# A change to a kernel

A Trainium2 kernel in raw Bass. Each change is traced through the code before it is run; then its result is given, and at the end why.

## The inputs

From the reference program:

~~~python
D_MODEL = 2048
BATCH = 1
SEQ = 256
DEPTH = 2
CHUNK = 64
EPS = 1e-6
D_MIX = D_MODEL
D_LRU = D_MIX // 2
LRU_BLOCKS = 16
LRU_BLOCK = D_LRU // LRU_BLOCKS
CONV_WIDTH = 4
LRU_C = 8.0
HEAD_DIM = 64
N_Q_HEADS = (D_MIX - D_LRU) // HEAD_DIM
N_KV_HEADS = 2
Q_PER_KV = N_Q_HEADS // N_KV_HEADS
Q_DIM = N_Q_HEADS * HEAD_DIM
KV_DIM = N_KV_HEADS * HEAD_DIM
IN_COLS = 2 * D_LRU + Q_DIM + 2 * KV_DIM
WINDOW = 128
WINDOW_CHUNKS = WINDOW // CHUNK
S5_GROUP = 16
S5_GROUPS = D_MODEL // S5_GROUP
S5_STATE = 64
D_FF = 4 * D_MODEL
N_EVEN = (DEPTH + 1) // 2
N_ODD = DEPTH // 2
NEG_INF = -1e30
kernel_name = "hybrid_rglru_swa_sink_s5_trunk"
~~~

The reference program's inputs, by name, type and shape:

~~~text
x: float32 [1, 256, 2048]
mix_norm_e: float32 [1, 2048]
w_in_e: float32 [1, 2048, 3328]
conv_w: float32 [1, 4, 1024]
conv_b: float32 [1, 1024]
lru_wa: float32 [1, 16, 64, 64]
lru_ba: float32 [1, 1024]
lru_wx: float32 [1, 16, 64, 64]
lru_bx: float32 [1, 1024]
lru_lambda: float32 [1, 1024]
q_gain: float32 [1, 64]
k_gain: float32 [1, 64]
sinks: float32 [1, 16]
w_out_e: float32 [1, 2048, 2048]
mix_norm_o: float32 [1, 2048]
s5_lam_re: float32 [1, 128, 64]
s5_lam_im: float32 [1, 128, 64]
s5_log_step: float32 [1, 128]
s5_b_re: float32 [1, 128, 64, 16]
s5_b_im: float32 [1, 128, 64, 16]
s5_c_re: float32 [1, 128, 16, 64]
s5_c_im: float32 [1, 128, 16, 64]
s5_d: float32 [1, 2048]
w_glu: float32 [1, 2048, 4096]
ffn_norm: float32 [2, 2048]
w_up: float32 [2, 2048, 8192]
w_down: float32 [2, 8192, 2048]
~~~

## The kernel

This version passes the check below. Parts that the changes do not touch are left out, as marked.

~~~python
from contextlib import ExitStack, contextmanager
import math
import concourse.bass as bass
from concourse import mybir
F32 = mybir.dt.float32
F32R = mybir.dt.float32r
ACT = mybir.ActivationFunctionType
ALU = mybir.AluOpType
AX = mybir.AxisListType
P = 128
D = 2048
L = 256
KC = D // P
EPS = 1e-6
DL = D // 2
LC = DL // P
NKV = 2
NH = 2 * LC + NKV
HD = 64
CH = 64
NCH = L // CH
QKV0 = 2 * DL
LRU_C = 8.0
FF = 4 * D
QTR = FF // D
UK = 4
NU = KC // UK
TW = 2 * P
NT = 64
TPC = 4
SH = 16
CT = 4
NC4 = L // CT
NSLOT = 6
S_IN, S_OUT, S_DIR, S_COS, S_SIN, S_ALL = 0, 512, 1024, 1280, 1536, 2048
TWO_PI_INV = 1.0 / (2.0 * math.pi)
MAGIC = 1.5 * 2.0 ** 23
PI_HI = 6.28125
PI_MID = 0.0019350051879882812
PI_LO = 2.0 * math.pi - PI_HI - PI_MID
# ... lines 41 to 47 stand in the diff
P_GT = P_XB + 4
P_OUT = P_GT + 4
P_MLP0 = P_OUT + 8
P_GLU = P_MLP0 + 16 * QTR
P_MLP1 = P_GLU + 16
SLOT_SUM, SLOT_WIDE, SLOT_Q = 1, 4, 5
ATT0 = 6
GATE0 = ATT0 + 2 * LC
G_MIX0, G_MIX1, G_FF0, G_FF1, C_D, C_CW, C_CB = 0, 16, 32, 48, 64, 80, 112
N_PCOL = 120
C_BA, C_BX, C_LAM, C_QG, C_KG = 0, 8, 16, 24, 25
N_PCOL2 = 26
N_PAR = 20
class Tally:
    def __init__(self, sem, value=0):
        self.sem, self.start, self.count, self.seen = sem, value, 0, 0
    @property
    def value(self):
        return self.start + self.count
    def skip(self, n):
        self.count += n
        self.seen += n
    def inc(self, ins):
        ins.then_inc(self.sem, 1)
        self.skip(1)
    def wait(self, eng, n=1):
        self.skip(n)
        eng.wait_ge(self.sem, self.value)
    def again(self, eng):
        eng.wait_ge(self.sem, self.value)
@contextmanager
def trips(eng, n, *per_trip):
    entry = [t.value for t, _ in per_trip]
    seen = [t.seen for t, _ in per_trip]
    with eng.Fori(0, n) as i:
        for (t, k), at in zip(per_trip, entry):
            t.start, t.count = at + i * k, 0
        yield i
        for (t, k), was in zip(per_trip, seen):
            assert t.seen - was == k, (t.sem, t.seen - was, k)
    for (t, k), at, was in zip(per_trip, entry, seen):
        t.start, t.count, t.seen = at + n * k, 0, was + n * k
def trunk_kernel(nc, x, mix_norm_e, w_in_e, conv_w, conv_b, lru_wa, lru_ba, lru_wx, lru_bx, lru_lambda,
                 q_gain, k_gain, sinks, w_out_e, mix_norm_o, s5_lam_re, s5_lam_im, s5_log_step,
                 s5_b_re, s5_b_im, s5_c_re, s5_c_im, s5_d, w_glu, ffn_norm, w_up, w_down, out):
    w_in, w_out, w_gl = w_in_e[0], w_out_e[0], w_glu[0]
    ctx = ExitStack()
    with ctx:
        def sb(name, shape, dt=F32, on=ctx):
            return on.enter_context(nc.sbuf_tensor(name, shape, dt))
        def sem(name):
            return ctx.enter_context(nc.semaphore(name))
# ... lines 100 to 129 left out
        with ExitStack() as o:
            us = sb("us", [P, KC, TPC, NC4], on=o)
            ab = sb("ab", [P, 2, 2, TPC, 2, NC4], on=o)
            zb = sb("zb", [P, 2, TPC, 2, NC4], on=o)
            pp = sb("pp", [P, 2, 2, TPC, 2, NC4 + 1], on=o)
            yb = sb("yb", [P, 2, TPC, NC4], on=o)
            yt = sb("yt", [P, 4, L], on=o)
            uc = sb("uc", [P, 2, 2, CT, NC4], on=o)
            rss = sb("rss", [P, NC4], on=o)
# ... lines 139 to 206 left out
        u_loaded = [sem(f"u_loaded{s}") for s in range(2)]
# ... lines 208 to 238 left out
        conv_done = sem("conv_done")
        gates_mm = sem("gates_mm")
        gates_sg = sem("gates_sg")
        lru_u = sem("lru_u")
        lru_sq = sem("lru_sq")
        lru_a = sem("lru_a")
        lru_m2 = sem("lru_m2")
        lru_m = sem("lru_m")
        lru_h = sem("lru_h")
        lru_y = sem("lru_y")
        qk_sq = sem("qk_sq")
        qk_sum = sem("qk_sum")
        qk_var = sem("qk_var")
        qk_root = sem("qk_root")
        qk_norm = sem("qk_norm")
        qk_wide = sem("qk_wide")
        q_normed = sem("q_normed")
        kd_ready = sem("kd_ready")
        v_t = sem("v_t")
        v_ready = sem("v_ready")
        scored = sem("scored")
        maxed = sem("maxed")
        expd = sem("expd")
        probs = sem("probs")
        p_t = sem("p_t")
        p_copied = sem("p_copied")
        att_o = sem("att_o")
        d_zero = sem("d_zero")
        d_loaded = sem("d_loaded")
        ct_mm = sem("ct_mm")
        ct_ready = sem("ct_ready")
        bp_ready = sem("bp_ready")
        cti_ident = sem("cti_ident")
        win_ready = sem("win_ready")
        kd1_ready = sem("kd1_ready")
        k_mm = sem("k_mm")
        kx_ready = sem("kx_ready")
        wout_ready = sem("wout_ready")
        uc_ready = sem("uc_ready")
        pp_zero = sem("pp_zero")
        last_squares = sem("last_squares")
        half_done = sem("half_done")
        half_crossed = sem("half_crossed")
        half_read = sem("half_read")
        half_final = sem("half_final")
        x_turned = sem("x_turned")
# ... lines 285 to 290 stand in the diff
        s5_rho = sem("s5_rho")
        s5_g = sem("s5_g")
        s5_p = sem("s5_p")
        s5_sum = sem("s5_sum")
        s5_y = sem("s5_y")
        s5_ge = sem("s5_ge")
        s5_hi = sem("s5_hi")
        zeroed = sem("zeroed")
        block = ctx.enter_context(nc.Block())
        braw = bc[:, 0].rearrange("p k (j h) -> p k j h", h=SH)
        craw = bc[:, 1].rearrange("p k (c n) -> p k c n", c=KC)
        kshift = bc.rearrange("p w k (c n) -> p (w k) c n", c=KC)
        kdir = stg.rearrange("p b (c n) -> p (b c) n", n=TPC * HD)
        identg = ident.rearrange("p (t g h) -> p g t h", t=TPC, g=2)
        W = [s5w[:, k, :] for k in range(20)]
        step, a, hb, tmp, s2, c2, ac, ea, th = W[:9]
        lre, lim = lcol[:, 0, :], lcol[:, 1, :]
        em1, mask, t1, t2_, sinb, cosb, X, Y = W[9:17]
        cr, ci, n2 = coef[:, 0, :], coef[:, 1, :], W[19]
        S = [ls[:, k, :] for k in range(6)]
        def steps_of(c):
            return slice(TPC * c, TPC * c + TPC)
        def win_bank():
            return px[:, 0:2, 0:4 * (HD + SH)].rearrange("p b (t n) -> p b t n", t=2)
        def ct_bank():
            return px[:, 2, 0:2 * HD].rearrange("p (k n) -> p k n", k=2)
        def ct_of(c, k):
            return cti[:, c % 2, :, k * (HD + SH):k * (HD + SH) + SH]
        def v_bank(c):
            bank = ps[:, 1] if c % 2 and c < V_ALONE else px[:, 0]
            return bank.rearrange("p (t k n) -> p t k n", t=TPC, k=2)
        def y_bank():
            return px[:, 2, 0:L].rearrange("p (t n) -> p t n", t=TPC)
        def rho_bank():
            return px[:, 1, :].rearrange("p (t k n) -> p t k n", t=TPC, k=2)
        def g_bank():
            return px[:, 3, :].rearrange("p (t k n) -> p t k n", t=TPC, k=2)
        def glu_unit(u):
            s, h = divmod(u, 2)
            return s, (P_GLU + h) % 2
        def slot_of(c):
            n = c % NSLOT
            return slot[:, n, :] if n < 4 else slot_last[:, :] if n == 4 else slot_over_sums[:, :]
        def cos_of(c):
            return slot_of(c)[:, S_COS:S_SIN].rearrange("p (t n) -> p t n", t=TPC).unsqueeze(2)\
                .to_broadcast([P, TPC, 2, NC4])
        def sin_of(c):
            return slot_of(c)[:, S_SIN:S_ALL].rearrange("p (t k n) -> p t k n", t=TPC, k=2)
        root18 = pb[0:NH, 0].rearrange("p n q -> p (n q)")[:, 0:L]
        def out_unit(u):
            return (u // 2, 2 + u % 2) if u < 8 else (u % 4, (u - 8) // 4)
        def out_banks(p):
            b = 2 * ((P_OUT + p) % 2)
            return ps[:, b:b + 2, :] if p < 2 else px[:, 2 * (p - 2):2 * (p - 2) + 2, :]
        def squares_of(j, c):
            return pt[:, j % 2].rearrange("p n q -> p (n q)")[:, c * L:c * L + L]
        def wide_root(half):
            return px[:, half // 2, (half % 2) * L:(half % 2) * L + L]
# ... lines 349 to 355 stand in the diff
            return 4 + 41 * c // 15
        def wide(t, s):
            return t[:, s].rearrange("p (k a) n -> p k (a n)", k=2)
        def turned_x(b, h):
            return px[:, 2 * (b % 2) + h, :]
        def block_banks(g0, b):
            return 2 * ((g0 + b) % 2)
        def gain(col):
            return pcol[:, bass.ds(col, 1)]
        def double_pairs(eng, n_pairs, body, *per_pair, first=0, last=0):
            for j in range(first):
                body(j, j % 2)
            mid = (n_pairs - first - last) // 2
            if mid:
                with trips(eng, mid, *per_pair) as i:
                    body(i * 2 + first, 0)
                    body(i * 2 + (first + 1), 1)
            for j in range(n_pairs - last, n_pairs):
                body(j, j % 2)
        @block.sync
        def _(sp):
            def load_pair(g, wide, row0, col0, turn=0):
                for s in range(NU):
                    if not (isinstance(g, int) and g == 0):
                        sp.wait_ge(lo_split, (g - 1) * NU + (s + 1))
                    src = wide[bass.ds(row0 + (s + turn) % NU * UK * P, UK * P), bass.ds(col0, TW)]
                    sp.dma_start(raw[:, s], src.rearrange("(c p) n -> p c n", p=P)).then_inc(landed[s], 16)
            def load_block(g, src, row0, col0):
                for u in range(2 * NU):
                    sp.wait_ge(lo_split, (g - 1) * NU + (u + 1))
                    rows = src[bass.ds(row0 + u * 2 * P, 2 * P), bass.ds(col0, 512)]
                    sp.dma_start(wide(raw, u % NU), rows.rearrange("(c p) n -> p c n", p=P)).then_inc(landed[u % NU], 16)
            def load_mlp(g0, layer, quarters=QTR, blocks=False):
                with sp.Fori(0, quarters) as q:
                    with sp.Fori(0, 8) as j:
                        load_pair(q * 16 + j + g0, w_up[layer], 0, q * D + j * TW)
                    if blocks:
                        with sp.Fori(0, 4) as b:
                            load_block(q * 16 + b * 2 + (g0 + 8), w_down[layer], q * D, b * 512)
                    else:
                        with sp.Fori(0, 8) as j:
                            load_pair(q * 16 + j + (g0 + 8), w_down[layer], q * D, j * TW)
            def load_x(b):
                sp.dma_start(xin[:, :, bass.ts(b, 512)], x[0].rearrange("(a p) d -> p a d", p=P)[:, :, bass.ts(b, 512)])\
                    .then_inc(x_loaded[b], 16)
# ... lines 401 to 420 left out
                    half = slice(64 * h, 64 * h + 64)
                    sp.dma_start(wax[half, k, :, half],
                                  w[0].rearrange("(c h) i j -> h i c j", h=2)[h]).then_inc(wax_loaded, 16)
                load_pair(P_Q + 3 + k, w_in, 0, (3 + k) * TW + QKV0)
            with sp.Fori(0, 8) as j:
                load_pair(j + P_XB, w_in, 0, j * TW)
            for u in range(4 * NU):
                p, s = out_unit(u)
                sp.wait_ge(lo_split, P_OUT * NU + u - NU + 1)
                src = w_out[s * UK * P:(s + 1) * UK * P, p * TW:(p + 1) * TW]
                sp.dma_start(raw[:, u % NU], src.rearrange("(c p) n -> p c n", p=P)).then_inc(landed[u % NU], 16)
            for j in range(4, 8):
                load_pair(P_OUT + j, w_out, 0, j * TW)
            load_mlp(P_MLP0, 0, QTR - 1)
            g = P_MLP0 + 16 * (QTR - 1)
            with sp.Fori(0, 8) as j:
                load_pair(j + g, w_up[0], 0, j * TW + (QTR - 1) * D)
            for j in range(2):
                load_pair(g + 8 + j, w_down[0], (QTR - 1) * D, j * TW)
            sp.wait_ge(unit_done, (g + 8) * NU)
            def load_rows(c):
                if c >= NSLOT:
                    sp.wait_ge(s5_v, c - NSLOT + 1)
                sp.dma_start(slot_of(c)[:, S_IN:S_OUT], par_d[c][:, S_IN:S_OUT]).then_inc(rows_loaded[c % NSLOT], 16)
            def load_rest(c):
                if c >= NSLOT:
                    sp.wait_ge(s5_y, c - NSLOT + 1)
                sp.dma_start(slot_of(c)[:, S_OUT:S_ALL], par_d[c][:, S_OUT:S_ALL]).then_inc(rest_loaded[c % NSLOT], 16)
            sp.wait_ge(kd_stored, 16)
            for j in range(2, 8):
                load_pair(g + 8 + j, w_down[0], (QTR - 1) * D, j * TW)
                if j - 2 < NSLOT - 1:
                    load_rows(j - 2)
                    load_rest(j - 2)
            def load_glu(u):
                s, h = divmod(u, 2)
                sp.wait_ge(lo_split, P_GLU * NU + u - NU + 1)
                src = w_gl[s * UK * P:(s + 1) * UK * P, h * D:h * D + TW]
                sp.dma_start(raw[:, u % NU], src.rearrange("(c p) n -> p c n", p=P)).then_inc(landed[u % NU], 16)
            def load_third(s):
                sp.wait_ge(lo_split, (P_GLU + 1) * NU + s + 1)
                src = w_gl[s * UK * P:(s + 1) * UK * P, TW:2 * TW]
                sp.dma_start(raw[:, s], src.rearrange("(c p) n -> p c n", p=P)).then_inc(landed[s], 16)
            def load_turned(c):
                sp.wait_ge(y_stored[c % 2], 16 * (c // 2 + 1))
                if c >= 4:
                    sp.wait_ge(a2_ready, 48 + c - 3)
                sp.dma_start(yt[:, c % 4, :], y_d[c]).then_inc(y_loaded[c % 4], 16)
            for u in range(2 * NU):
                load_glu(u)
            sp.wait_ge(rss_ready, 1)
            load_rows(NSLOT - 1)
            load_rest(NSLOT - 1)
            load_rows(NSLOT)
            load_rows(NSLOT + 1)
            for c in range(KC):
                sp.wait_ge(s5_ge, c + 1)
                sp.dma_start(y_d[c].rearrange("(t q) (j n) -> (q j) t n", t=TPC, j=CT), yb[:, c % 2])\
                    .then_inc(y_stored[c % 2], 16)
                if c + NSLOT < KC:
                    load_rest(c + NSLOT)
                if c + NSLOT + 2 < KC:
                    load_rows(c + NSLOT + 2)
                if c >= 1:
                    load_turned(c - 1)
            load_turned(KC - 1)
            for s in range(NU):
                load_third(s)
            load_pair(P_GLU + 3, w_gl, 0, TW + D)
            with sp.Fori(2, 8) as j:
                for h in range(2):
                    load_pair(j * 2 + (h + P_GLU), w_gl, 0, j * TW + h * D)
            load_mlp(P_MLP1, 1, blocks=True)
            frames = out[0].rearrange("(a p) d -> p a d", p=P)
            g = P_MLP1 + 16 * (QTR - 1) + 8
            for b in range(3):
                sp.wait_ge(pair_read, g + 2 * (b + 1))
                sp.dma_start(frames[:, :, bass.ts(b, 512)], xin[:, :, bass.ts(b, 512)]).then_inc(out_stored, 16)
            for h in range(2):
                sp.wait_ge(pair_read, g + 7 + h)
                sp.dma_start(frames[:, h, bass.ts(3, 512)], xin[:, h, bass.ts(3, 512)]).then_inc(out_stored, 16)
            sp.wait_ge(out_stored, 16 * 5)
        @block.tensor
        def _(pe):
            mm = nc.tensor.matmul
            pe.wait_ge(consts, 1)
            pe.wait_ge(gain_loaded, 16)
            nc.tensor.transpose(px[:, 3, 0:KC], prow[0:KC, :], ident[0:KC, 0:KC]).then_inc(gain_t, 1)
            def channels_major(i):
                pe.wait_ge(x_loaded[i // 2], 16)
                if i >= 3:
                    pe.wait_ge(x_copied, i - 2)
                    pe.wait_ge(a1_ready, i - 2)
                for c in range(2):
                    for a in range(2):
                        last = nc.tensor.transpose(px[:, i % 3, c * L + a * P:c * L + a * P + P],
                                                   xin[:, a, bass.ts(2 * i + c, P)], ident[:, :])
                last.then_inc(xt_done, 1)
            def first_unit(u):
                s, h = divmod(u, 2)
                pe.wait_ge(lo_split, u + 1)
                pe.wait_ge(a1_ready, 2 * (s + 1))
                for t in range(2):
                    for c in range(UK):
                        k = s * UK + c
                        cols = slice(t * P, t * P + P)
                        mm(ps[:, 2 * h + t, :], Wh[:, u % NU, c, cols], A1[:, k, :], start=(k == 0), stop=False)
                        last = mm(ps[:, 2 * h + t, 0:L], Wl[:, u % NU, c, cols], A1[:, k, 0:L],
                                  start=False, stop=(k == KC - 1))
                last.then_inc(unit_done, 1)
            def token_block(g, d, at, freed, before=None, by_halves=False):
                pe.wait_ge(pair_read, freed)
                def products(u, h):
# ... lines 534 to 751 left out
            def s5_rows_and_kernels(c):
                pe.wait_ge(bp_ready, c + 1)
                pe.wait_ge(ct_ready, c + 1)
                if c == 0:
                    pe.wait_ge(cti_ident, 2)
                if c >= 1:
                    pe.wait_ge(win_ready, c)
                    pe.wait_ge(kx_ready, c)
                for t in range(TPC):
                    for k in range(2):
                        for g in range(2):
                            own = slice(64 * g, 64 * g + 64)
                            n = k * (HD + SH)
                            last = mm(win_bank()[own, t // 2, t % 2, n:n + HD + SH],
                                      bp[own, c % 2, k, t].rearrange("p h j -> p (h j)"),
                                      cti[own, c % 2, t, k * SH:k * SH + HD + SH], start=True, stop=True)
                last.then_inc(k_mm, 1)
            def prepare(n):
                if n == prepared_at(0):
                    s5_c_columns(0)
                for c in range(KC):
                    if n == prepared_at(c) + 1:
                        s5_rows_and_kernels(c)
                        if c + 1 < KC:
                            s5_c_columns(c + 1)
            def mlp(g0, a1_at, a1_unit, a2_at, norm, hook):
                def up(j, d, q=0, quarter0=True):
                    pair(q * 16 + j + g0, (g0 + d) % 2, A1, a1_ready, a1_at, a1_unit)
                    if quarter0 and isinstance(j, int) and j == 0:
                        channel_sum(norm)
                def down(j, d, q=0):
                    pair(q * 16 + j + (g0 + 8), (g0 + d) % 2, A2, a2_ready, q * 8 + a2_at, 2)
                for q in range(QTR - 1):
                    for j in range(8):
                        up(j, j % 2, q, q == 0)
                        hook(q * 16 + j)
                    for j in range(8):
                        down(j, j % 2, q)
                        hook(q * 16 + 8 + j)
                double_pairs(pe, 8, lambda j, d: up(j, d, QTR - 1, False))
                def last_down(j, d):
                    if isinstance(j, int) and j == 7:
                        halved_pair((QTR - 1) * 16 + j + (g0 + 8), (g0 + d) % 2, A2)
                    else:
                        down(j, d, QTR - 1)
# ... lines 797 to 803 stand in the diff
                if 2 <= c < V_ALONE:
                    pe.wait_ge(s5_rot, c - 1)
                if c >= V_ALONE:
                    pe.wait_ge(s5_rot, c)
                for t in range(TPC):
                    for k in range(2):
                        for g in range(2):
                            own = slice(64 * g, 64 * g + 64)
                            n = S_IN + (2 * t + k) * HD
                            last = mm(v_bank(c)[own, t, k, :], slot_of(c)[own, n:n + HD], us[own, c, t, :],
                                      start=True, stop=True)
                last.then_inc(s5_v, 1)
            def s5_out(c):
                pe.wait_ge(s5_sum, c + 1)
                if c >= 1:
                    pe.wait_ge(s5_ge, c)
                direct = slot_of(c)[:, S_DIR:S_COS].rearrange("p (t n) -> p t n", t=TPC)
                for t in range(TPC):
                    for g in range(2):
                        own = slice(64 * g, 64 * g + 64)
                        mm(y_bank()[own, t, :], direct[own, t], us[own, c, t, :], start=True, stop=False)
                    for k in range(2):
                        for g in range(2):
                            own = slice(64 * g, 64 * g + 64)
                            n = S_OUT + (2 * t + k) * HD
                            last = mm(y_bank()[own, t, :], slot_of(c)[own, n:n + HD], pp[own, c % 2, 0, t, k, 0:NC4],
                                      start=False, stop=(k == 1))
                last.then_inc(s5_y, 1)
            def position_sum(squares, first, last):
                for j in range(CT):
                    done = mm(sum_bank(3)[:, 0:NC4], comb[:, (CT - j) % CT:(CT - j) % CT + P], squares[:, j::CT],
                              start=first and j == 0, stop=last and j == CT - 1)
                return done
            pe.wait_ge(squared, 23)
            position_sum(ss[:, 0], True, False)
            position_sum(ss[:, 1], False, False)
            pe.wait_ge(last_squares, 1)
            position_sum(cross[:, (P_GLU - 1) % 2, 0], False, False)
            pe.wait_ge(last_squares, 2)
            position_sum(cross[:, (P_GLU - 1) % 2, 1], False, True).then_inc(rms_sum, 1)
            pe.wait_ge(rms_var, 3)
            def glu_piece(n):
                u, t = divmod(n, 2)
                s, d = glu_unit(u)
                if n == 0:
                    pe.wait_ge(pair_read, P_GLU)
                if n == 3:
                    pe.wait_ge(s5_rot, V_ALONE - 1)
# ... lines 852 to 908 left out
        def _(act):
# ... lines 910 to 918 left out
            def split(g, s):
                act.wait_ge(landed[s], (g + 1) * 16)
                if not (isinstance(g, int) and g == 0):
                    act.wait_ge(unit_done, (g - 1) * NU + (s + 1))
                fn(Wh[:, s], raw[:, s], ACT.Copy).then_inc(hi_split, 1)
# ... lines 924 to 926 left out
            def pair(g, d, nxt=True, before=None, beside=None, late=0):
                if nxt:
                    for s in range(NU - late):
                        split(g + 1, s)
# ... lines 931 to 936 left out
                for s in range(NU - late, NU):
                    split(g + 1, s)
# ... lines 939 to 949 left out
            for i in range(KC // 2):
# ... lines 951 to 956 left out
                if i % 2 == 1:
                    for u in (i - 1, i):
                        split(u // NU, u % NU)
# ... lines 960 to 963 left out
            split(2, 0)
            split(2, 1)
            act.wait_ge(unit_done, 2 * NU - 1)
            cross_terms(0)
            split(2, 2)
            act.wait_ge(unit_done, 2 * NU)
            cross_terms(1)
            split(2, 3)
# ... lines 972 to 1040 left out
            def out_split(u):
                split(P_OUT + u // NU, u % NU)
# ... lines 1043 to 1082 left out
            def mlp(g0, hook, last_hook):
# ... lines 1084 to 1102 left out
                split(g + 1, 0)
                split(g + 1, 1)
# ... lines 1105 to 1144 left out
            def s5_decay(c):
# ... lines 1146 to 1149 left out
                fn(rho_bank()[:, :, :, 1:NC4],
                   rho4[:, steps_of(c)].unsqueeze(2).unsqueeze(3).to_broadcast([P, TPC, 2, NC4 - 1]), ACT.Copy)\
# ... lines 1152 to 1161 left out
            root.inc(fn(rss[:, :], nv[:, 0:NC4], ACT.Sqrt))
            split(P_GLU, 2)
            split(P_GLU, 3)
# ... lines 1165 to 1167 left out
            for c in range(KC):
# ... lines 1169 to 1173 left out
                if c in (10, 12, 14):
                    split(P_GLU + 1, (c - 10) // 2)
            s5_high(KC - 3)
            split(P_GLU + 1, 3)
# ... lines 1178 to 1193 left out
            split(P_GLU + 2, 0)
            split(P_GLU + 2, 1)
            act.wait_ge(unit_done, (P_GLU + 2) * NU - 1)
            cross_terms(P_GLU % 2)
            split(P_GLU + 2, 2)
            act.wait_ge(unit_done, (P_GLU + 2) * NU)
            cross_terms((P_GLU + 1) % 2)
            split(P_GLU + 2, 3)
# ... lines 1202 to 1205 left out
            def token_mlp(g0):
# ... lines 1207 to 1215 left out
                def downs(q, n=8):
                    for j in range(n):
                        for s in range(NU):
                            split(q * 16 + (g0 + 9 + j), s)
# ... lines 1220 to 1230 left out
        def _(dve):
# ... lines 1232 to 1240 left out
            def split(g, s):
                dve.wait_ge(hi_split, g * NU + (s + 1))
                tt(Wl[:, s], raw[:, s], Wh[:, s].bitcast(F32), ALU.subtract).then_inc(lo_split, 1)
# ... lines 1244 to 1258 left out
            for i in range(KC // 2):
# ... lines 1260 to 1267 left out
                if i % 2 == 1:
                    for u in (i - 1, i):
                        split(u // NU, u % NU)
# ... lines 1271 to 1284 left out
            rs2 = rs[:, :].unsqueeze(1).to_broadcast([P, 2, L])
            def pair(g, d, nxt=True, before=None, beside=None, dest=None, late=0, after=None):
                if nxt:
                    for s in range(NU - late):
                        split(g + 1, s)
# ... lines 1290 to 1354 left out
            split(2, 0)
            split(2, 1)
            evict(0, 0, qT[:, 0:2])
            parameters()
            split(2, 2)
            evict(1, 1, qT[:, 2:4])
            split(2, 3)
            rms()
            link(tt(qT[:, 0:4], qT[:, 0:4], rs[:, :].unsqueeze(1).to_broadcast([P, 4, L]), ALU.mult))
# ... lines 1364 to 1379 left out
            def softmax_norm(i):
# ... lines 1381 to 1384 left out
                tt(pb[:, d, 0, 0:CH], pb[:, d, 0, 0:CH], am[:, d, 4, 0:1].to_broadcast([P, CH]), ALU.mult)
                tt(pb[:, d, 1:NCH], pb[:, d, 1:NCH], am[:, d, 4, 1:NCH].unsqueeze(2).to_broadcast([P, NCH - 1, P]),
# ... lines 1387 to 1435 left out
            for s in range(NU):
                split(P_OUT, s)
                beside(7 * NU + s)
            def out_split(u):
                split(P_OUT + u // NU, u % NU)
# ... lines 1441 to 1505 left out
            def mlp(g0, hook):
# ... lines 1507 to 1510 left out
                def halved_down(j, d):
                    c = (g0 + d) % 2
                    g = (QTR - 1) * 16 + j + (g0 + 8)
                    split(g + 1, 0)
                    split(g + 1, 1)
# ... lines 1516 to 1523 left out
                for q in range(QTR - 1):
                    for j in range(8):
                        up(g0, j, j % 2, q, q == 0, beside=lambda s: hook(q * 16 + j, s))
                    for j in range(8):
                        down(j, j % 2, q, beside=lambda s: hook(q * 16 + 8 + j, s))
                double_pairs(dve, 8, lambda j, d: up(g0, j, d, QTR - 1, False), (hi, 2), (seq, 2))
                double_pairs(dve, 8, lambda j, d: halved_down(j, d) if isinstance(j, int) and j == 7 else down(j, d, QTR - 1),
                             last=2)
            def token_mlp(g0):
                def token_up(j, d, q=0):
                    up(g0, j, d, q, isinstance(q, int) and q == 0, after=q * 8 + j + (g0 + 1))
                def block_read(b, h, q):
                    to = xin[:, h, bass.ts(b, 512)]
                    tt(to, ps[:, block_banks(g0, b) + h, :], to, ALU.add).then_inc(pair_read, 1)
                def downs(q):
                    for b in range(4):
                        g = q * 16 + (g0 + 8 + 2 * b)
                        last = isinstance(q, int) and q == QTR - 1 and b == 3
                        for u in range(NU if last else 2 * NU):
                            split(g + 1 + u // NU, u % NU)
                        if last:
                            dve.wait_ge(half_done, 2)
                            block_read(b, 0, q)
                        dve.wait_ge(unit_done, (g + 2) * NU)
                        if isinstance(q, int) and q == 0:
                            dve.wait_ge(x_moved, b + 1)
                        for h in range(1 if last else 0, 2):
                            block_read(b, h, q)
                double_pairs(dve, 8, token_up, (hi, 2), (seq, 2), first=2)
                downs(0)
                with trips(dve, QTR - 2, (hi, 8), (seq, 8)) as q:
                    double_pairs(dve, 8, lambda j, d: token_up(j, d, q + 1), (hi, 2), (seq, 2))
                    downs(q + 1)
                double_pairs(dve, 8, lambda j, d: token_up(j, d, QTR - 1), (hi, 2), (seq, 2))
                downs(QTR - 1)
            def prepare(n, s):
                for c in range(KC):
                    if n == prepared_at(c) + 2 and s == 2:
                        dve.wait_ge(win_ready, c + 1)
                        dve.wait_ge(kd1_ready, c + 1)
                        to = kx[:, c].rearrange("p (b t h) -> p b t h", b=2, t=2)
                        diagonal = kd1[:, c % 2].rearrange("p (b t) h -> p b t h", b=2)
                        link(tt(to, win_bank()[:, :, :, 0:SH], diagonal, ALU.add))
                        tt(to, win_bank()[:, :, :, SH + 2 * HD:2 * SH + 2 * HD], to, ALU.add).then_inc(kx_ready, 1)
            mlp(P_MLP0, prepare)
            sums.wait(dve)
# ... lines 1570 to 1577 stand in the diff
                if c >= 2:
                    dve.wait_ge(s5_z, c - 1)
                tt(ab[:, c % 2, 0], v_bank(c), cos_of(c), ALU.mult)
                tt(ab[:, c % 2, 1], v_bank(c), sin_of(c), ALU.mult).then_inc(s5_rot, 1)
            def s5_scan(c):
                dve.wait_ge(s5_z, c + 1)
                dve.wait_ge(s5_rho, c + 1)
                if c >= 1:
                    dve.wait_ge(s5_p, c)
                nc.vector.tensor_tensor_scan(px[:, 3, :], px[:, 1, :], zb[:, c % 2].rearrange("p t k n -> p (t k n)"),
                                             0.0, ALU.mult, ALU.add).then_inc(s5_g, 1)
                dve.wait_ge(s5_g, c + 1)
                if c >= 2:
                    dve.wait_ge(s5_y, c - 1)
                tt(pp[:, c % 2, 0, :, :, 1:NC4 + 1], g_bank(), cos_of(c), ALU.mult)
                tt(pp[:, c % 2, 1, :, :, 1:NC4 + 1], g_bank(), sin_of(c), ALU.mult).then_inc(s5_p, 1)
# ... lines 1594 to 1599 stand in the diff
            for s in range(NU):
                split(P_GLU + 1, s)
            def glu_gate(j, c):
                gate.wait(dve)
                link(tt(cross[:, c], cross[:, c], cross[:, 1 - c], ALU.mult))
                xs = xT[:, bass.ds(j - 1, 2), :].rearrange("p c (n i) -> p c i n", i=CT)
                tt(xs, xs, cross[:, c].rearrange("p c (i n) -> p c i n", i=CT), ALU.add).then_inc(x_final, 1)
                operand_from_x(j - 1, G_FF1)
            def glu(j, d):
                c = (P_GLU + d) % 2
                pair(j + P_GLU, c)
                if d == 1:
                    glu_gate(j, c)
            split(P_GLU + 2, 0)
            split(P_GLU + 2, 1)
            evict(P_GLU, P_GLU % 2)
            split(P_GLU + 2, 2)
            evict(P_GLU + 1, (P_GLU + 1) % 2)
            split(P_GLU + 2, 3)
            glu_gate(1, (P_GLU + 1) % 2)
            with trips(dve, 7, (hi, 1), (seq, 1), (gate, 1)) as i:
                glu(i * 2 + 2, 0)
                glu(i * 2 + 3, 1)
            token_mlp(P_MLP1)
        @block.gpsimd
        def _(pool):
            tt = nc.gpsimd.tensor_tensor
            seq = Tally(pool_seq)
            xf = Tally(x_final)
            def link(ins):
                seq.inc(ins)
                seq.again(pool)
            link(nc.gpsimd.memset(ident[:, :], 0.0))
            link(nc.gpsimd.memset(ones[:, :], 1.0))
            link(nc.gpsimd.memset(comb[:, :], 0.0))
            link(nc.gpsimd.memset(comb[:, 0::CT], 1.0))
            link(nc.gpsimd.memset(hsel[:, :], 0.0))
            link(nc.gpsimd.memset(hsel[0:64, 16:17], 1.0))
            link(nc.gpsimd.memset(hsel[64:P, 17:18], 1.0))
            nc.gpsimd.affine_select(out=ident[:, :], in_=ident[:, :], compare_op=ALU.not_equal, fill=1.0, base=0,
                                    pattern=[[-1, P]], channel_multiplier=1).then_inc(consts, 1)
            pool.wait_ge(consts, 1)
            def rows(col, src, n):
                pool.dma_start(prow[col:col + n, :], src.rearrange("(c p) -> c p", p=P)).then_inc(par_loaded, 16)
            def rows2(col, src, n):
                pool.dma_start(prow2[col:col + n, :], src.rearrange("(c p) -> c p", p=P)).then_inc(par_loaded, 16)
# ... lines 1646 to 1663 left out
            link(nc.gpsimd.tensor_copy(rsel[:, :, :], ident[0:NP2, 0:NH].unsqueeze(2).to_broadcast([NP2, NH, HD])))
            link(nc.gpsimd.tensor_copy(root_parts[:, :], ident[0:NP2, P - 1:P].to_broadcast([NP2, L])))
            nc.gpsimd.tensor_copy(rsel[32:NP2], ident[32:NP2, 32:NP2].unsqueeze(2).to_broadcast([NH, NH, HD]))\
# ... lines 1667 to 1746 left out
            for j in range(4):
                c = slice(2 * j, 2 * j + 2)
                pool.wait_ge(xb_ready, j + 1)
                def column(k):
                    return pcol[:, k + 2 * j:k + 2 * j + 2].unsqueeze(2).to_broadcast([P, 2, L])
# ... lines 1752 to 1773 left out
            def double_turns(cos, sin, count, n):
# ... lines 1775 to 1777 left out
                c1, s1 = [v[:, :, n - 1:n].to_broadcast([P, count, n]) for v in (cos, sin)]
# ... lines 1779 to 1829 left out
            def b_powers(c):
                if c >= 2:
                    pool.wait_ge(k_mm, c - 1)
                braws = [braw[:, k, steps_of(c)].unsqueeze(3).to_broadcast([P, TPC, SH, CT]) for k in range(2)]
                weights = [ep[:, k, steps_of(c)].unsqueeze(2).to_broadcast([P, TPC, SH, CT]) for k in range(2)]
# ... lines 1835 to 1842 left out
                tt(kd1[:, c % 2], idm[:, :].unsqueeze(1).to_broadcast([P, TPC, SH]),
                   dcol[:, steps_of(c)].unsqueeze(2).to_broadcast([P, TPC, SH]), ALU.mult).then_inc(kd1_ready, 1)
# ... lines 1845 to 1854 left out
            def c_powers(c):
                pool.wait_ge(ct_ready, c + 1)
                pool.wait_ge(bp_ready, min(c + 2, KC))
                cs = [ct_of(c, k).unsqueeze(3).to_broadcast([P, TPC, SH, CT]) for k in range(2)]
                ls_ = [lamp[:, k, steps_of(c)].unsqueeze(2).to_broadcast([P, TPC, SH, CT]) for k in range(2)]
# ... lines 1860 to 1870 left out
            for g in range(2):
                own = slice(64 * g, 64 * g + 64)
                nc.gpsimd.tensor_copy(cti[own, :, :, SH:SH + HD].rearrange("p b t n -> p (b t) n"),
                                      ident[own, own].unsqueeze(1).to_broadcast([64, 2 * TPC, HD])).then_inc(cti_ident, 1)
            pool.wait_ge(cti_ident, 2)
            b_powers(0)
            for c in range(KC):
                turns(c)
                if c >= 1:
                    store(c - 1)
                if c + 1 < KC:
                    b_powers(c + 1)
                c_powers(c)
            store(KC - 1)
            pool.wait_ge(ct_mm, KC)
            nc.gpsimd.memset(kshift, 0.0).then_inc(d_zero, 1)
            pool.wait_ge(d_zero, 3)
            pool.wait_ge(kx_ready, KC)
            for i in range(CT):
                for j in range(i + 1):
                    pool.dma_start(kshift[j::CT, i], kx[CT - 1 - i + j::CT]).then_inc(kd_shifted, 16)
            for b in range(2):
                pool.wait_ge(stg_stored[b], 16 * (KC // 2))
            pool.wait_ge(kd_shifted, 16 * 10)
            for i in range(CT):
                last = nc.gpsimd.tensor_copy(kdir.rearrange("p c (n i) -> p i c n", i=CT)[:, i], kshift[:, i])
            link(last)
            pool.dma_start(par_d[:, :, S_DIR:S_COS].rearrange("c p n -> p c n"), kdir).then_inc(kd_stored, 16)
            pool.wait_ge(kd_stored, 16)
            nc.gpsimd.memset(pp[:, :, :, :, :, 0:1], 0.0).then_inc(pp_zero, 1)
            def input_rows(i):
                b = i % 2
                pool.wait_ge(u_stored[b], 16 * (i // 2 + 1))
                if i >= 2:
                    pool.wait_ge(u_loaded[b], 16 * (i // 2))
                pool.dma_start(us[:, 2 * i:2 * i + 2].rearrange("p c t n -> p (c t) n"),
                               u_d[2 * i:2 * i + 2].rearrange("c (t q) (j n) -> (q j) (c t) n", t=TPC, j=CT))\
                    .then_inc(u_loaded[b], 16)
            pool.wait_ge(rms_sum, 2)
            xf.skip(8 * (QTR - 1))
            zero_squares()
            for i in range(KC // 2 - 1):
                xf.wait(pool)
                add_squares(xT[:, 2 * i:2 * i + 2, :])
                if i >= 1:
# ... lines 1916 to 1922 stand in the diff
                tt(us[:, c], us[:, c], rss[:, :].unsqueeze(1).to_broadcast([P, TPC, NC4]), ALU.mult).then_inc(us_ready, 1)
            def s5_turned(c):
                pool.wait_ge(s5_rot, c + 1)
                if c >= 2:
                    pool.wait_ge(s5_g, c - 1)
                tt(zb[:, c % 2], ab[:, c % 2, 0], ab[:, c % 2, 1, :, ::-1, :], ALU.subtract).then_inc(s5_z, 1)
            def s5_unturned(c):
                pool.wait_ge(s5_p, c + 1)
                both = pp[:, c % 2, :, :, :, 1:NC4 + 1]
                tt(both[:, 0], both[:, 0], both[:, 1, :, ::-1, :], ALU.add).then_inc(s5_sum, 1)
            def s5_low(c):
# ... lines 1934 to 1941 stand in the diff
                    s5_unturned(c - 1)
                for i in inputs_beside(c):
                    s5_input(i)
                if 6 <= c < KC - 2:
                    s5_low(c - 6)
            s5_unturned(KC - 1)
            for c in range(KC - 8, KC):
                s5_low(c)
            norm_squares(4, 0)
_INS = ["x", "mix_norm_e", "w_in_e", "conv_w", "conv_b", "lru_wa", "lru_ba", "lru_wx", "lru_bx", "lru_lambda",
        "q_gain", "k_gain", "sinks", "w_out_e", "mix_norm_o", "s5_lam_re", "s5_lam_im", "s5_log_step",
        "s5_b_re", "s5_b_im", "s5_c_re", "s5_c_im", "s5_d", "w_glu", "ffn_norm", "w_up", "w_down"]
_OUTS = [((1, L, D), "float32")]
def kernel(**inputs):
    import numpy as _np
    import concourse.bacc as _bacc
    from concourse import mybir as _mybir
    from concourse.bass_utils import run_bass_kernel_spmd as _run
    nc = _bacc.Bacc("TRN2", target_bir_lowering=False, num_devices=1)
    arrays, args = {}, []
    for name in _INS:
        a = _np.ascontiguousarray(inputs[name])
        arrays[f"in_{name}_dram"] = a
        args.append(nc.dram_tensor(f"in_{name}_dram", a.shape, _mybir.dt.from_np(a.dtype), kind="ExternalInput").ap())
    for i, (shape, dtype) in enumerate(_OUTS):
        dt = _mybir.dt.from_np(_np.dtype(dtype))
        args.append(nc.dram_tensor(f"out_{i}_dram", shape, dt, kind="ExternalOutput").ap())
    trunk_kernel(nc, *args)
    r = _run(nc, [arrays], core_ids=[0])
    got = tuple(r.results[0][f"out_{i}_dram"] for i in range(len(_OUTS)))
    return got[0]
~~~

## The check

Each version is built for the chip and then run in the instruction-level simulator with its race detector on. The run must end, and the outputs must be finite and agree with the reference within bounds. A version can fail by a data race, a semaphore race, a deadlock, NaN or inf, wrong values, a read of memory that it has not written, or a refusal by the build. The simulator fills memory that was never written with NaN and refuses most reads of bytes that still belong to an earlier tile.

## Change 1, to the kernel above

~~~diff
--- before.py
+++ after.py
@@ -41,7 +41,7 @@
 PI_CLAMP = 3.1415925
 NP2 = 32 + NH
 V_ALONE = 13
-INPUTS_AHEAD = 6
+INPUTS_AHEAD = 3
 P_Q = 0
 P_KV = P_Q + 4
 P_XB = P_KV + 1
@@ -285,6 +285,7 @@
         x_moved = sem("x_moved")
         rss_ready = sem("rss_ready")
         us_ready = sem("us_ready")
+        us_first = sem("us_first")
         s5_v = sem("s5_v")
         s5_rot = sem("s5_rot")
         s5_z = sem("s5_z")
@@ -349,7 +350,7 @@
         def operands_behind(j):
             return ((0, 1), (2, 3), (4, 5, 6), (7,))[j]
         def inputs_beside(c):
-            return {0: (6,), 1: (7, 8), 2: (9,), 3: (10, 11), 4: (12,), 5: (13, 14), 6: (15,)}.get(c, ())
+            return {0: (3, 4), 1: (5,), 2: (6, 7), 3: (8,), 4: (9, 10), 5: (11,)}.get(c, (c + 6,) if c < KC - 6 else ())
         def sum_bank(n):
             return px[:, 0 if n == 3 else 3, 0:L]
         def prepared_at(c):
@@ -797,7 +798,10 @@
                 double_pairs(pe, 8, last_down, last=2)
             mlp(P_MLP0, 8, 2, 16, 2, prepare)
             def s5_in(c):
-                pe.wait_ge(us_ready, c + 1)
+                if c == 0:
+                    pe.wait_ge(us_first, 1)
+                else:
+                    pe.wait_ge(us_ready, c)
                 pe.wait_ge(rows_loaded[c % NSLOT], 16 * (c // NSLOT + 1))
                 if c == 1:
                     pe.wait_ge(pair_read, P_GLU)
@@ -1570,8 +1574,10 @@
             ts(nv[:, 0:NC4], sum_bank(3)[:, 0:NC4], 1.0 / D, EPS, ALU.mult, ALU.add).then_inc(rms_var, 1)
             root.wait(dve)
             inv_root(nv[:, 0:NC4], rss[:, :], nw[:, 0:NC4], done=rss_ready)
+            dve.wait_ge(rss_ready, 1)
+            dve.wait_ge(u_loaded[0], 16)
+            tt(us[:, 0], us[:, 0], rss[:, :].unsqueeze(1).to_broadcast([P, TPC, NC4]), ALU.mult).then_inc(us_first, 1)
             split(P_GLU, 2)
-            split(P_GLU, 3)
             def s5_rotate(c):
                 dve.wait_ge(s5_v, c + 1)
                 dve.wait_ge(rest_loaded[c % NSLOT], 16 * (c // NSLOT + 1))
@@ -1594,6 +1600,8 @@
             s5_rotate(0)
             dve.wait_ge(pp_zero, 1)
             for c in range(KC):
+                if c == V_ALONE - 1:
+                    split(P_GLU, 3)
                 if c + 1 < KC:
                     s5_rotate(c + 1)
                 s5_scan(c)
@@ -1916,7 +1924,6 @@
                     input_rows(i - 1)
             xf.skip(1)
             input_rows(KC // 2 - 2)
-            input_rows(KC // 2 - 1)
             def s5_input(c):
                 i = c // 2
                 pool.wait_ge(u_loaded[i % 2], 16 * (i // 2 + 1))
@@ -1934,8 +1941,9 @@
                 pool.wait_ge(s5_hi, c + 1)
                 tt(A2[:, c, L:2 * L], yt[:, c % 4, :], A2[:, c, 0:L].bitcast(F32), ALU.subtract).then_inc(a2_ready, 1)
             pool.wait_ge(rss_ready, 1)
-            for c in range(INPUTS_AHEAD):
+            for c in range(1, INPUTS_AHEAD):
                 s5_input(c)
+            input_rows(KC // 2 - 1)
             for c in range(KC):
                 s5_turned(c)
                 if c >= 1:
~~~

### Trace

1. Hunks in order.
- `INPUTS_AHEAD` goes from 6 to 3, which sets the number of pool `s5_input` calls before the chunk loop.
- New semaphore `us_first`.
- `inputs_beside` gets a new table and a `(c + 6,)` default.
- PE `s5_in`: chunk 0 waits `us_first` at 1, chunk c waits `us_ready` at c.
- DVE: a new in-place multiply of `us[:, 0]` by `rss`, with waits on `rss_ready` and `u_loaded[0]`. `split(P_GLU, 3)` is removed here; it reads `raw[:, 3]` and `Wh[:, 3]`, writes `Wl[:, 3]` and increments `lo_split`.
- DVE chunk loop: `split(P_GLU, 3)` is added at c == V_ALONE - 1 = 12.
- Pool: `input_rows(KC // 2 - 1)` = `input_rows(7)` leaves its old place.
- Pool: the early loop is `range(1, 3)`, then `input_rows(7)`.

2. Coverage of `us`. Chunk 0 is scaled by DVE, and chunks 1 and 2 by the early pool loop. `inputs_beside` gives 3,4 / 5 / 6,7 / 8 / 9,10 / 11 for c = 0..5, then 12, 13, 14, 15 for c = 6..9. At c = 10 the test `c < KC - 6` (10 < 10) is false, so the result is empty. Each chunk 1..15 is scaled once, in rising order.

3. Count of `us_ready`. Chunk 1 makes it 1, chunk 2 makes it 2, chunk 15 makes it 15. PE waits for c on chunk c: 1 for chunk 1, 8 for chunk 8, 15 for chunk 15. Chunk 0 has its own semaphore with one increment. The counts match.

4. Does the new DVE multiply read landed and finished data? `us[:, 0:2]` is written by `input_rows(0)`, which increments `u_loaded[0]` by 16. The next DMA on that semaphore is `input_rows(2)`, which first waits `u_loaded[b]` at `16 * (i // 2)` = 16. So a value of 16 can come only from DMA 0 in full. The Trainium skill's DMA page warns about two DMAs in flight sharing a semaphore; that wait prevents it. `rss` is produced on the same engine, and the skill says the Vector engine's pipeline flush does not make a same-engine read-after-write safe; `dve.wait_ge(rss_ready, 1)` supplies the wait. The operands are SBUF fp32 `[P, TPC, NC4]` with a broadcast of `rss`, the form the pool multiply already has, and both inputs start at partition 0.

5. Does moving `input_rows(7)` starve anyone? It needs `u_stored[1]` at 64 and `u_loaded[1]` at 48. `input_rows(5)` brings `u_loaded[1]` to 48 and is issued earlier. `s5_input(1)` and `s5_input(2)` need `u_loaded[0]` at 16 and `u_loaded[1]` at 16. The calls for c = 1, 2 have i = 0, 1, both loaded by then. Chunks 14 and 15 need `u_loaded[1]` at 64, and are called at c = 8 and 9, after the moved DMA. `us[:, 14:16]` is disjoint from chunks 0..2. This closes.

6. Who waits on the increment that moved? `split(g, s)` waits `hi_split` at `g * NU + (s + 1)`, then increments `lo_split`, so `split(P_GLU, 3)` supplies count 4·P_GLU + 4. The last printed pieces of the preceding phase are `split(g + 1, 0)` and `split(g + 1, 1)` in `halved_down`, with g = 48 + 7 + P_MLP0 + 8 = P_MLP0 + 63 = P_GLU - 1. Then comes `split(P_GLU, 2)`. DVE therefore enters the chunk loop with `lo_split` = 4·P_GLU + 3.

7. The SP side. `for u in range(2 * NU): load_glu(u)` runs u = 0..7, and each waits `lo_split` at `P_GLU * NU + u - NU + 1`:
- u = 0: 4·P_GLU - 3.
- u = 4: 4·P_GLU + 1.
- u = 6: 4·P_GLU + 3, which is met.
- u = 7: 4·P_GLU + 4, which only the moved split gives.
The wait has a purpose: u = 7 overwrites `raw[:, 3]`, which still holds unit 3.

8. Is the split reachable while SP stands at u = 7? The following SP lines, in program order, are `sp.wait_ge(rss_ready, 1)`, `load_rows(NSLOT - 1)` and `load_rest(NSLOT - 1)`, the loads of chunk 5. Before this point SP loaded chunks j - 2 = 0..4 only, because of `if j - 2 < NSLOT - 1`. Chunk 5's rows are therefore never issued.

9. PE. `s5_in(5)` waits `rows_loaded[c % NSLOT]` at `16 * (c // NSLOT + 1)`, which is `rows_loaded[5]` at 16. No other printed line increments that semaphore. The sixth increment of `s5_v` never comes.

10. DVE by hand. `s5_rotate(0)` runs first. At c = 0 come `s5_rotate(1)` and `s5_scan(0)`. Trips c = 1, 2, 3 call rotates 2, 3, 4, whose rows are loaded. Trip c = 4 calls `s5_rotate(5)`, which starts with `dve.wait_ge(s5_v, 6)`. Step 9 shows that value is out of reach. The split stands at c == 12, eight trips later. The y stores (`y_stored`) also sit behind the same SP wait; their consumer's lines are left out, and at worst they stop the chain sooner. Either way c = 12 is not reached.

11. Could something else break the cycle? ACT's `split(P_GLU, 3)` increments only `hi_split`, through `fn(Wh[:, s], ...)`. Its `landed[3]` is met by `load_glu(3)`, which waits just 4·P_GLU, reached before this phase: the splits of P_GLU - 1 end at that count. DVE is a single program-order stream, so the split cannot overtake the wait in `s5_rotate(5)`. SP likewise has no way round u = 7. The cycle is SP (u = 7) on DVE's split, DVE on PE's `s5_v`, PE on `rows_loaded[5]`, and that on SP.

12. Remaining place: the split's new neighbours. At c = 12 it would precede `s5_rotate(13)`, and its `raw[:, 3]` would still hold unit 3, since u = 7 is held. No data overwrite arises. PE's use of unit 3 in the interleaved GLU pieces is partly in left-out lines and is not needed for the verdict.

13. Weighing. The new multiply, the renumbered `us_ready` and the moved DMA all close. The moved split makes a circular wait independent of timing: SP needs `lo_split` 4·P_GLU + 4 before loading chunk 5, and DVE gives it only after chunk 12. No race or wrong read was found ahead of it in the printed lines. The forecast is a deadlock, with SP at `load_glu(7)` and DVE no further than `s5_rotate(5)`.

Verdict before the run: it deadlocks (chance of passing: 3 in 100).

### Result

The version deadlocked.

~~~text
DeadlockException: Deadlock detected!
simulate(): machine quiescent with 5 timeline(s) still parked — deadlock:
  Core 0: PE waits for SP, SP waits for DVE, DVE waits for PE.
  The program has branches, so an instruction said to be still to come may never run.
  Core 0: PE is stuck at I-7260 (EventSemaphore, just before kernel.py:817): rows_loaded5 (Sem123) is 0 and must be >= 16. SP I-465 (DMACopy, kernel.py:445) would add 16, but comes 1 instruction after I-463, where SP is stuck; 1 more instruction would add to it.
  Core 0: SP is stuck at I-463 (DMACopy, kernel.py:460): lo_split (Sem147) is 343 and must be >= 344. DVE I-15129 (TensorTensor, kernel.py:1247) would add 1, but comes 64 instructions after I-15026, where DVE is stuck; 140 more instructions would add to it.
  Core 0: DVE is stuck at I-15026 (EventSemaphore, just before kernel.py:1586): s5_v (Sem223) is 5 and must be >= 6. PE I-7276 (Matmult, kernel.py:817) would add 1, but comes 16 instructions after I-7260, where PE is stuck; 10 more instructions would add to it.
  Core 0: ACT is stuck at I-12348 (EventSemaphore, just before kernel.py:1161): s5_y (Sem230) is 2 and must be >= 3. PE I-7302 (Matmult, kernel.py:833) would add 1, but comes 41 instructions after I-7260, where PE is stuck; 13 more instructions would add to it.
  Core 0: PL is stuck at I-17680 (EventSemaphore, just before kernel.py:1935): s5_rot (Sem224) is 5 and must be >= 6. DVE I-15028 (TensorTensor, kernel.py:1587) would add 1, but comes 2 instructions after I-15026, where DVE is stuck; 10 more instructions would add to it.
~~~

## Trying a fix

Steps 7 to 11 found this fault: SP at `load_glu(7)` has `lo_split` 343 of 344, PE has `rows_loaded5` 0 of 16, and DVE has `s5_v` 5 of 6. The deferred split must precede `s5_rotate(5)`; trip 0 also defers it past `s5_rotate(0)`.

~~~diff
--- before.py
+++ after.py
@@ -1601,5 +1601,5 @@
             dve.wait_ge(pp_zero, 1)
             for c in range(KC):
-                if c == V_ALONE - 1:
+                if c == 0:
                     split(P_GLU, 3)
                 if c + 1 < KC:
~~~

DVE reached trip 4 in the failed run, so a split in trip 0 is reachable and brings `lo_split` to 344. SP then loads chunk 5 and goes on to the y stores. Counts and split order stay as they were. The remaining risk is a fault beyond chunk 5 that the deadlock hid: inputs 13 to 15 now follow `s5_low` calls on the pool, and some PE and ACT order is left out. By the printed waits these close. Chance of passing: 88 in 100.

The patched version passed the check.

The run confirms the cure, though not on a chip: the wait cycle is gone, and no fault past chunk 5 showed. "must precede `s5_rotate(5)`" holds only while SP's order stays; moving `load_glu(7)` directly behind chunk 5's loads (not run) would shift that bound to a later chunk. It would not free trip 12 by itself, since `load_rest(6)`, which `s5_rotate(6)` needs, would still stand behind its wait. The patch gives up most of the deferral, trip 12 becoming trip 0. The forecast's "By the printed waits these close" leaves PE and ACT order in left-out lines open.

## Why change 1 failed

The rule is that an increment may move later on its engine only if nothing before its new place depends on what is queued behind a wait for it. It follows from program order on each engine. Before the change, the split ahead of the chunk loop let SP pass `load_glu(7)` and reach chunk 5's loads. A chip would hang too (not run): these are ordinary semaphore waits, and the Trainium skill's page on debugging hangs names unsatisfiable waits as a cause.

The trace in hindsight. The forecast was right; steps 7 and 8 decided it. Three side remarks are false:
- Step 9, "No other printed line increments that semaphore": `load_rows(c + NSLOT + 2)` at c = 3 loads chunk 11, also on `rows_loaded[5]`. It too is behind the SP wait.
- Step 10, of `y_stored`, "their consumer's lines are left out": `load_turned` is printed and waits on it. The result settles the doubt about an earlier stop: ACT parks on `s5_y`, and DVE did reach `s5_rotate(5)`.
- Step 13, "only after chunk 12": the split opens trip 12, before `s5_rotate(13)` and `s5_scan(12)`.

Step 12 leaves PE's use of unit 3 open, on left-out lines. Neither run tests it with the split at trip 12: the first stopped sooner, and the patched version splits in trip 0.

To carry over. When an increment is moved later on one engine, find every wait that needs that count, list what the waiting queue issues after it in program order, and check that the moved increment's engine needs none of it first, directly or through another engine.
